# A change to a kernel

A Trainium2 kernel in raw Bass. Each change is traced through the code before it is run; then its result is given, and at the end why.

## The inputs

From the reference program:

~~~python
D_MODEL = 1024
BATCH = 1
SEQ = 128
DEPTH = 1
DEC_BATCH = 1
DEC_SEQ = 1024
PAST_LEN = 128
GRID_W = 64
N_HEADS = 8
QK_NOPE_DIM = 64
QK_ROPE_DIM = 32
V_HEAD_DIM = 64
QK_DIM = QK_NOPE_DIM + QK_ROPE_DIM
Q_LORA_RANK = 256
KV_LORA_RANK = 128
MLA_WIDTH = N_HEADS * V_HEAD_DIM
POOL_WIDTH = D_MODEL - MLA_WIDTH
POOL_WINDOWS = (2, 4, 8, 16)
N_POOL_GROUPS = len(POOL_WINDOWS)
POOL_GROUP = POOL_WIDTH // N_POOL_GROUPS
IN_COLS = Q_LORA_RANK + KV_LORA_RANK + QK_ROPE_DIM + POOL_WIDTH
D_FF = 4 * D_MODEL
Q_BLOCK = 128
ROPE_THETA = 10000.0
AXIS_ROPE = QK_ROPE_DIM // 2
N_FREQ = AXIS_ROPE // 2
EPS = 1e-6
ATTN_SCALE = 1.0 / math.sqrt(QK_DIM)
kernel_name = "hybrid_mla_pool_dit_step"
_drawn_inputs = setup_inputs
def setup_inputs(seed: int = 0) -> dict:
    key = jax.random.key(seed)
    ks = jax.random.split(key, 24)
    f = jnp.float32
    nrm = lambda k, shape, s: jax.random.normal(k, shape, f) * s
    return {
        'x_prompt': nrm(ks[0], (BATCH, SEQ, D_MODEL), 1.0),
        'x_sample': nrm(ks[1], (DEC_BATCH, DEC_SEQ, D_MODEL), 1.0),
        'cache_ckv': nrm(ks[2], (DEC_BATCH, DEPTH, PAST_LEN, KV_LORA_RANK), 1.0),
        'cache_krope': nrm(ks[3], (DEC_BATCH, DEPTH, PAST_LEN, QK_ROPE_DIM), 1.0),
        'c': nrm(ks[4], (DEC_BATCH, D_MODEL), 1.0),
        'c_ctx': nrm(ks[5], (D_MODEL,), 1.0),
        'w_ada': nrm(ks[6], (DEPTH, D_MODEL, 6 * D_MODEL), 0.5 * D_MODEL ** -0.5),
        'b_ada': nrm(ks[7], (DEPTH, 6 * D_MODEL), 0.1),
        'norm1': 1.0 + nrm(ks[8], (DEPTH, D_MODEL), 0.05),
        'w_in': nrm(ks[9], (DEPTH, D_MODEL, IN_COLS), D_MODEL ** -0.5),
        'q_norm': 1.0 + nrm(ks[10], (DEPTH, Q_LORA_RANK), 0.05),
        'w_qb': nrm(ks[11], (DEPTH, Q_LORA_RANK, N_HEADS * QK_DIM), Q_LORA_RANK ** -0.5),
        'kv_norm': 1.0 + nrm(ks[12], (DEPTH, KV_LORA_RANK), 0.05),
        'w_kvb': nrm(ks[13], (DEPTH, KV_LORA_RANK, N_HEADS * (QK_NOPE_DIM + V_HEAD_DIM)), KV_LORA_RANK ** -0.5),
        'w_pool': nrm(ks[14], (DEPTH, N_POOL_GROUPS, POOL_GROUP, POOL_GROUP), POOL_GROUP ** -0.5),
        'pool_scale': 1.0 + nrm(ks[15], (DEPTH, POOL_WIDTH), 0.05),
        'w_o': nrm(ks[16], (DEPTH, D_MODEL, D_MODEL), D_MODEL ** -0.5),
        'norm2': 1.0 + nrm(ks[17], (DEPTH, D_MODEL), 0.05),
        'w1': nrm(ks[18], (DEPTH, D_MODEL, D_FF), D_MODEL ** -0.5),
        'w2': nrm(ks[19], (DEPTH, D_FF, D_MODEL), D_FF ** -0.5),
        'final_norm': 1.0 + nrm(ks[20], (D_MODEL,), 0.05),
    }
def setup_inputs(seed=0):
    import zlib
    import numpy as np
    out = dict(_drawn_inputs(seed))
    spreads = {}
    factors = {'cache_ckv': 8.0, 'cache_krope': 8.0, 'q_norm': 8.0, 'pool_scale': 5.434, 'norm2': 3.567}
    for name, (base, spread) in spreads.items():
        noise = np.random.default_rng([zlib.crc32(name.encode()), seed]).standard_normal(out[name].shape)
        drawn = base * np.exp(spread * noise) if base else spread * noise
        out[name] = __import__('jax').numpy.asarray(drawn.astype(out[name].dtype))
    for name, factor in factors.items():
        out[name] = (out[name] * factor).astype(out[name].dtype)
    return out
~~~

## The kernel

This version passes the check below. Parts that the changes do not touch are left out, as marked.

~~~python
from contextlib import ExitStack
import concourse.bass as bass
import numpy as np
from concourse import mybir
F32 = mybir.dt.float32
F32R = mybir.dt.float32r
BF16 = mybir.dt.bfloat16
ACT = mybir.ActivationFunctionType
ALU = mybir.AluOpType
AX_X = mybir.AxisListType.X
AX_XY = mybir.AxisListType.XY
P = 128
D = 1024
DC = D // P
LAT = 1024
LT = LAT // P
# ... lines 17 to 19 left out
NTOK = T * P
NKEY = LAT + 2 * P
LKEY = LAT + P
H = 8
NOPE, ROPE, VD = 64, 32, 64
QK = NOPE + ROPE
QL, KVL = 256, 128
POOLW = 512
G = 4
WINDOWS = (2, 4, 8, 16)
EDGE = max(WINDOWS) // 2
# ... lines 31 to 33 left out
BLK = 3
# ... lines 35 to 39 left out
WH = 2 * P + NOPE
# ... lines 41 to 44 left out
def key_col(t):
    return {CTX: LKEY, CACHE: LAT}.get(t, t * P)
# ... lines 47 to 56 left out
def build(nc, a):
    with ExitStack() as whole:
        sb, sem = memory(nc, whole), signals(nc, whole)
        k = Kept()
        k.banks = whole.enter_context(nc.psum_tensor("bank", [P, 8, 512], F32))
        k.bank = [k.banks[:, i, :] for i in range(8)]
# ... lines 63 to 78 left out
        with ExitStack() as ab:
            sb = memory(nc, ab)
            k.qnT = [sb(f"qnT{x}", [P, 2, NTOK], F32R) for x in "hl"]
            k.ckvT = [sb(f"ckvT{x}", [P, NKEY], F32R) for x in "hl"]
            k.krT = sb("krT", [P, NKEY])
# ... lines 84 to 86 left out
            k.attn = sbr("attn", [P, H * VD // P, NTOK])
# ... lines 88 to 101 left out
class Modulation:
# ... lines 103 to 118 left out
    def high(self, act, n):
# ... lines 120 to 122 left out
        self.nc.scalar.activation(self.parts[0][:, n % self.np, :], self.raw[:, n % self.nr, :],
                                  ACT.Copy).then_inc(self.hi_done, 1)
    def low(self, eng, n, c):
        cut = slice(c * 512, (c + 1) * 512)
        eng.wait_ge(self.hi_done, n + 1)
        eng.tensor_tensor(self.parts[1][:, n % self.np, cut], self.raw[:, n % self.nr, cut],
                          self.parts[0][:, n % self.np, cut].bitcast(F32), ALU.subtract).then_inc(self.ready[c], 1)
# ... lines 130 to 138 left out
def project_phase(nc, a, k):
    with ExitStack() as ctx:
        sb, sem = memory(nc, ctx), signals(nc, ctx)
        bank = k.bank
# ... lines 143 to 193 left out
        def main_band(t, g):
            variant = {0: 0, LT - 1: 2, CTX: 3}.get(t, 1)
            return bandr[:, (4 * g + variant) * P:(4 * g + variant + 1) * P]
        def pool_bank(t):
            return {LT - 1: bank[0], CTX: bank[1]}.get(t, bank[7])
        def side_band(g, after):
            at = 4 * G * P + (2 * g + after) * EDGE
            return bandr[:, at:at + EDGE]
        with nc.Block() as block:
# ... lines 203 to 257 left out
            def _(pool):
                def split_lo(n):
# ... lines 260 to 263 left out
                    else:
                        pool.wait_ge(raw_hi, sum(x[3] is not None for x in staged[:n + 1]))
                        nc.gpsimd.tensor_tensor(lo, wraw[:, n % 2, 0:w], hi.bitcast(F32), ALU.subtract).then_inc(raw_done, 1)
                def gate_context(r):
                    v = g1_acc[:, r // 4, 1, :]
                    pool.wait_ge(g1_lat, 2 * r + 2)
                    for c in range(2):
                        at = DC + 2 * (r % 4) + c
                        nc.gpsimd.tensor_scalar(g1_raw[:, c, :], g1_raw[:, c, :], k.sf[:, at:at + 1], None, ALU.mult).then_inc(g1_ctx, 1)
# ... lines 273 to 297 left out
            def _(act):
# ... lines 299 to 313 left out
                def projected(t):
# ... lines 315 to 318 left out
                    nc.scalar.activation(us[0][:, t % 4, :], pu[:, 0:POOLW], ACT.Copy).then_inc(u_hi, 1)
                    if t >= 1:
                        act.wait_ge(sm_ready, t)
                    nc.scalar.activation(pf[:, :], pa[:, 0:PA], ACT.Copy).then_inc(pf_ready, 1)
# ... lines 323 to 329 left out
                def small_hi(t, n):
                    act.wait_ge(smT_ready, n + 1)
                    at = key_col(t)
                    s = bank[6]
                    if t != CACHE:
                        for c in range(2):
                            nc.scalar.activation(k.qnT[0][:, c, t * P:(t + 1) * P], s[:, c * P:(c + 1) * P], ACT.Copy,
                                                 scale=k.cols[:, C_QN + c:C_QN + c + 1])
                    gain = 1.0 if t == CACHE else k.cols[:, C_KVN:C_KVN + 1]
                    nc.scalar.activation(k.ckvT[0][:, at:at + P], s[:, 2 * P:3 * P], ACT.Copy, scale=gain)
                    nc.scalar.activation(k.krT[NOPE:QK, at:at + P], s[0:ROPE, 3 * P:4 * P], ACT.Copy).then_inc(sm_hi, 1)
                def split_hi(n):
# ... lines 342 to 345 left out
                    nc.scalar.activation(hi, wraw[:, n % 2, 0:w], ACT.Copy).then_inc(raw_hi, 1)
                def pooled_high(t):
# ... lines 348 to 350 left out
                    nc.scalar.activation(pT[0][:, :], pooled[:, :], ACT.Copy).then_inc(pooled_hi, 1)
                def mixed(t):
                    act.wait_ge(mix_ready, t + 1)
                    for g in range(G):
                        op = nc.scalar.activation(k.mixT[:, g, t * P:(t + 1) * P], pool_bank(t)[:, g * P:(g + 1) * P], ACT.Copy,
# ... lines 356 to 388 left out
            def _(dve):
# ... lines 390 to 395 left out
                def h_split(t):
# ... lines 397 to 401 left out
                    nc.vector.tensor_tensor(hT[1][:, t % 2, :], hf[:, :], hT[0][:, t % 2, :].bitcast(F32),
                                            ALU.subtract).then_inc(h_ready, 1)
                def projected(t):
                    pu = bank[3 + 2 * (t % 2)]
                    dve.wait_ge(u_hi, t + 1)
                    nc.vector.tensor_tensor(us[1][:, t % 4, :], pu[:, 0:POOLW], us[0][:, t % 4, :].bitcast(F32),
                                            ALU.subtract).then_inc(u_ready, 1)
# ... lines 409 to 425 left out
                def small_lo(t, n):
                    dve.wait_ge(sm_hi, n + 1)
                    at = key_col(t)
                    s = bank[6]
                    if t != CACHE:
                        for c in range(2):
                            cut = slice(t * P, (t + 1) * P)
                            nc.vector.scalar_tensor_tensor(k.qnT[1][:, c, cut], s[:, c * P:(c + 1) * P],
                                                           k.cols[:, C_QN + c:C_QN + c + 1],
                                                           k.qnT[0][:, c, cut].bitcast(F32), ALU.mult, ALU.subtract)
                    gain = 1.0 if t == CACHE else k.cols[:, C_KVN:C_KVN + 1]
                    nc.vector.scalar_tensor_tensor(k.ckvT[1][:, at:at + P], s[:, 2 * P:3 * P], gain,
                                                   k.ckvT[0][:, at:at + P].bitcast(F32), ALU.mult,
                                                   ALU.subtract).then_inc(sm_done, 1)
                def pooled_split(t):
                    variant = {0: 0, LT - 1: 2, CTX: 3}.get(t, 1)
# ... lines 442 to 447 left out
                    nc.vector.tensor_tensor(pT[1][:, :], pooled[:, :], pT[0][:, :].bitcast(F32), ALU.subtract).then_inc(pooled_ready, 1)
                def gate_latent(r):
                    v = g1_acc[:, r // 4, 0, :]
                    dve.wait_ge(g1_loaded, 16 * (r + 1))
                    for c in range(2):
                        at = 2 * (r % 4) + c
                        if r or c:
                            dve.wait_ge(g1_lat, 2 * r + c)
                        if r % 4 == 0 and c == 0:
                            nc.vector.tensor_scalar(v, g1_raw[:, c, :], k.sf[:, at:at + 1], None, ALU.mult).then_inc(g1_lat, 1)
                        else:
                            nc.vector.scalar_tensor_tensor(v, g1_raw[:, c, :], k.sf[:, at:at + 1], v, ALU.mult, ALU.add).then_inc(g1_lat, 1)
                def gate_columns():
                    at = 2 * DC
                    dve.wait_ge(g1_filled, 1)
                    for j in range(2):
                        nc.vector.tensor_tensor(k.mod[:, at:at + DC, j], bank[5][:, 0:2 * DC].rearrange("p (c j) -> p c j", j=2)[:, :, j],
                                                k.cols[:, C_BADA + at:C_BADA + at + DC], ALU.add)
# ... lines 466 to 477 left out
                for j in range(2):
                    nc.vector.tensor_tensor(k.silu[:, :, 2 + j], sf[:, j * DC:(j + 1) * DC], k.silu[:, :, j].bitcast(F32),
                                            ALU.subtract).then_inc(silu_done, 1)
# ... lines 481 to 622 left out
def attention_phase(nc, a, k):
    with ExitStack() as ctx:
        sb, sem = memory(nc, ctx), signals(nc, ctx)
        bank = k.bank
        V = sb("V", [P, LT + 2, H, 2 * VD], F32R)
        kT = [[sb(f"kT{x}{j}", [P, NKEY], F32R) for x in "hl"] for j in range(2)]
        qT = [[sb(f"qT{x}{j}", [P, NTOK], F32R) for x in "hl"] for j in range(2)]
        wh = [[sb(f"wh{x}{j}", [P, WH], F32R) for x in "hl"] for j in range(2)]
        ropeq = sb("ropeq", [P, NTOK])
# ... lines 632 to 639 left out
        with ExitStack() as early:
            sbe = memory(nc, early)
            wv = [sbe(f"wv{x}", [P, H * VD], F32R) for x in "hl"]
            wvr = sbe("wvr", [P, H * VD])
        out_l, cout_l = sb("out_l", [VD, 512]), sb("cout_l", [VD, P])
        ada_raw, acc = sb("ada_raw", [P, 2, 512]), [sb(f"ada_acc{j}", [P, 512]) for j in range(2)]
        prod = k.krT[:, 0:1024].rearrange("p (a b) -> p a b", a=2)
        tabq_loaded, wv_loaded = sem("tabq_loaded"), sem("wv_loaded")
        kr_doubled, setup_hi, setup_ready = sem("kr_doubled"), sem("setup_hi"), sem("setup_ready")
        wh_hi, wh_ready = sem("wh_hi"), sem("wh_ready")
        setup_filled, setup_freed, v_hi = sem("setup_filled"), sem("setup_freed"), sem("v_hi")
        side_filled, side_freed = sem("side_filled"), sem("side_freed")
        tabq_set, q_turned = sem("tabq_set"), sem("q_turned")
        q_nope, q_hi, q_lo, k_hi = sem("q_nope"), sem("q_hi"), sem("q_lo"), sem("k_hi")
        s_filled, nm_ready, p_exp, rs_ready, out_sum = sem("s_filled"), sem("nm_ready"), sem("p_exp"), sem("rs_ready"), sem("out_sum")
        ada_loaded, ada_lat, ada_prod, ada_ctx = sem("ada_loaded"), sem("ada_lat"), sem("ada_prod"), sem("ada_ctx")
        mod_filled, mod_read = sem("mod_filled"), sem("mod_read")
        t_filled, t_hi, t_lo, pv_done = sem("t_filled"), sem("t_hi"), sem("t_lo"), sem("pv_done")
        out_low = sem("out_low")
        c_filled, c_nm, c_exp, c_ready, c_high, c_low = (sem("c_filled"), sem("c_nm"), sem("c_exp"), sem("c_ready"),
                                                         sem("c_high"), sem("c_low"))
        NU = H * LT
        NPAIR = NU // 2
        KI = (LKEY // P + 1) // 2
        LAST = NU + 4
        NV = LT + 2
        KCUT = ((0, 512), (512, 1024), (1024, NKEY))
        SIDE_AT = {0: ("k", 0), 1: ("q", 0), 3: ("k", 1), 4: ("q", 1), 5: ("k", 2), 7: ("q", 2)}
        NADA = 16
        ADA0 = 3 * DC
# ... lines 670 to 675 stand in the diff
            mine = [(m - 1, 1), (m - 1, 2)] if odd else [(m - 2, 3), (m - 2, 4), (m - 1, 0)]
            return [KI * p + i for p, i in mine if 0 <= p < NPAIR]
        def values_of(u):
            m, odd = divmod(u, 2)
            mine = [(m - 2, 3), (m - 2, 4)] if odd else [(m - 2, 0), (m - 2, 1), (m - 2, 2)]
            return [KI * p + i for p, i in mine if 0 <= p < NPAIR]
        def width(i):
            return 512 if i % KI < KI - 1 else 256
        def half_read(u):
            n, off = divmod(u - 7, 4)
            return n if off == 0 and 0 <= n < NPAIR // 2 else None
        def side_of(u):
            h, x = divmod(u, LT)
            if x in SIDE_AT:
                kind, c = SIDE_AT[x]
                return (kind, 3 * (h + 1) + c) if h + 1 < H else None
            n = (u - 6) // 4
            return ("spread", n) if 0 <= n < NPAIR // 2 else None
        def side_read(what, n):
            return sum(x[0] != "q" for x in sides[:side_place[what, n] + 1])
        sides = [side_of(u) for u in range(LAST) if u >= 0 and side_of(u)]
# ... lines 697 to 702 stand in the diff
            if u < NU and u % LT in CTX_AT:
                ring.append(("ctx_" + CTX_AT[u % LT], u // LT))
            if u in MOD_AT:
                ring.append(("mod", MOD_AT[u]))
        place = {item: n for n, item in enumerate(ring)}
        def ring_bank(what, i):
            return ring_banks[place[what, i] % 4]
        def ring_free(pe, what, i):
            n = place[what, i] - 4
            if n < 0:
                return
            kind, j = ring[n]
# ... lines 715 to 721 stand in the diff
            return 0 <= u < NU and CTX_AT.get(u % LT) == what
        with nc.Block() as block:
            @block.sync
            def _(sp):
                sp.dma_start(k.krT[QK:P, :], k.krT[NOPE:QK, :]).then_inc(kr_doubled, 16)
                sp.dma_start(wvr[:], a["w_v"]).then_inc(wv_loaded, 16)
                sp.dma_start(ropeq[NOPE:P, :], a["ropeq"]).then_inc(tabq_loaded, 16)
                for u in range(NU):
                    h = u // LT + 2
                    if u % LT == 0 and h < H:
                        sp.wait_ge(wh_ready, h - 1)
                        sp.dma_start(k.whr[h % 2][:, :], a["w_head"][h]).then_inc(k.head_loaded[h % 2], 16)
                    if u in ADA_AT:
                        r = ADA_AT[u]
                        if r:
                            sp.wait_ge(ada_lat, 2 * r)
                            sp.wait_ge(ada_prod, 2 * r)
                        else:
                            sp.wait_ge(setup_freed, 6 + NV)
                        sp.dma_start(ada_raw[:].rearrange("p a b -> p (a b)"), a["w_ada"][ADA0 + r]).then_inc(ada_loaded, 16)
            @block.gpsimd
            def _(pool):
                def split_head(h):
                    j = h % 2
                    pool.wait_ge(wh_hi, h + 1)
                    nc.gpsimd.tensor_tensor(wh[j][1][:, :], k.whr[j][:, :], wh[j][0][:, :].bitcast(F32),
                                            ALU.subtract).then_inc(wh_ready, 1)
                def turn_query(n):
                    f = qf[n % 2]
                    if n == 3:
                        pool.wait_ge(tabq_set, 1)
                    pool.wait_ge(q_nope, n + 1)
                    nc.gpsimd.tensor_tensor(f[:, :], f[:, :], ropeq[:, n % 3 * BN:(n % 3 + 1) * BN], ALU.mult).then_inc(q_turned, 1)
                def low_query(n):
                    h, c = divmod(n, 3)
                    cut = slice(c * BN, (c + 1) * BN)
                    pool.wait_ge(q_hi, n + 1)
                    nc.gpsimd.tensor_tensor(qT[h % 2][1][:, cut], qf[n % 2][:, :], qT[h % 2][0][:, cut].bitcast(F32),
                                            ALU.subtract).then_inc(q_lo, 1)
# ... lines 761 to 768 left out
                def ada_context(r):
                    pool.wait_ge(ada_loaded, 16 * (r + 1))
                    if r == 0:
                        pool.wait_ge(setup_ready, 3)
                    for c in range(2):
                        if r:
                            pool.wait_ge(ada_ctx, 2 * r - 1 + c)
                        at = DC + 2 * (r % 4) + c
                        nc.gpsimd.tensor_scalar(prod[:, c, :], ada_raw[:, c, :], k.sf[:, at:at + 1], None, ALU.mult).then_inc(ada_prod, 1)
                    if r % 4 == 0 and r:
                        pool.wait_ge(mod_filled, r // 4)
                    pool.wait_ge(ada_prod, 2 * r + 2)
                    if r % 4 == 0:
                        nc.gpsimd.tensor_tensor(acc[1][:, :], prod[:, 0, :], prod[:, 1, :], ALU.add).then_inc(ada_ctx, 2)
                        return
                    for c in range(2):
                        if c:
                            pool.wait_ge(ada_ctx, 2 * r + 1)
                        nc.gpsimd.tensor_tensor(acc[1][:, :], acc[1][:, :], prod[:, c, :], ALU.add).then_inc(ada_ctx, 1)
                def normalise_ctx(h):
                    pool.wait_ge(c_exp, h + 1)
                    nc.gpsimd.tensor_tensor(crs[:, :], csum[:, :], k.minus[:, :], ALU.pow).then_inc(c_ready, 1)
# ... lines 791 to 799 stand in the diff
                        inverse_sum(u - 1)
                    if ctx_now(u - 1, "scores"):
                        g = (u - 1) // LT
                        normalise_ctx(g)
                    side = side_of(u - 2) if u >= 2 else None
                    if side and side[0] == "q":
                        low_query(side[1])
                    side = side_of(u - 1) if u else None
                    if side and side[0] == "q":
                        turn_query(side[1])
                    if u < NU and s == 7 and h + 2 < H:
                        split_head(h + 2)
                    if u in ADA_AT:
                        ada_context(ADA_AT[u])
            @block.scalar
            def _(act):
                def split_head(h):
                    j = h % 2
                    act.wait_ge(k.head_loaded[j], 16 * (h // 2 + 1))
                    nc.scalar.activation(wh[j][0][:, :], k.whr[j][:, :], ACT.Copy).then_inc(wh_hi, 1)
                def nope_query(n, b):
                    if n >= 2:
                        act.wait_ge(q_lo, n - 1)
                    nc.scalar.activation(qf[n % 2][0:NOPE, :], b[0:NOPE, 0:BN], ACT.Copy).then_inc(q_nope, 1)
                def read_query(n):
                    if n >= 2:
                        act.wait_ge(q_lo, n - 1)
                    nc.scalar.activation(qf[n % 2][:, :], ring_bank("q", n)[:, 0:BN], ACT.Copy).then_inc(q_nope, 1)
                def high_query(n):
                    h, c = divmod(n, 3)
                    if h == 0:
                        act.wait_ge(setup_freed, 4 + c)
                        act.wait_ge(q_nope, n + 1)
                    else:
                        act.wait_ge(q_turned, n - 2)
                    nc.scalar.activation(qT[h % 2][0][:, c * BN:(c + 1) * BN], qf[n % 2][:, :], ACT.Copy).then_inc(q_hi, 1)
                def high_key(n, b):
                    h, c = divmod(n, 3)
                    lo, hi = KCUT[c]
                    nc.scalar.activation(kT[h % 2][0][0:NOPE, lo:hi], b[0:NOPE, 0:hi - lo], ACT.Copy).then_inc(k_hi, 1)
# ... lines 840 to 844 left out
                    if u >= 4:
                        act.wait_ge(t_filled, KI * ((u - 4) // 2) + KI)
                    for part, (lo, hi) in enumerate(((0, 2), (2, 3))):
                        nc.scalar.activation(prow[:, s, lo * BN:hi * BN].rearrange("p (a b) -> p a b", b=BN), scores_in[:, lo:hi, :],
                                             ACT.Exp, bias=nm[:, s:s + 1], scale=SCALE,
                                             accum_out=psum[:, u % 8, part:part + 1]).then_inc(p_exp, 1)
                def exponent_ctx(h):
                    act.wait_ge(c_nm, 2 * h + 2)
                    if h:
                        act.wait_ge(c_filled, 3 * h - 1)
                    nc.scalar.activation(crow[:, :], ring_bank("ctx_scores", h)[:, 0:P], ACT.Exp, bias=cnm[:, 0:1], scale=SCALE,
                                         accum_out=csum[:, 0:1]).then_inc(c_exp, 1)
                def high(i):
                    act.wait_ge(t_filled, i + 1)
                    if i >= 3:
# ... lines 860 to 885 stand in the diff
                    if side and side[0] != "spread":
                        act.wait_ge(side_filled, side_place[side] + 1)
                        if side[0] == "q":
                            read_query(side[1])
                        else:
                            high_key(side[1], ring_bank("k", side[1]))
                    side = side_of(u - 2) if u >= 2 else None
                    if side and side[0] == "q":
                        high_query(side[1])
                    if u < NU and s == 6 and h + 2 < H:
                        split_head(h + 2)
                    if ctx_now(u - 1, "scores"):
                        g = (u - 1) // LT
                        exponent_ctx(g)
                    if ctx_now(u - 1, "turn"):
# ... lines 901 to 904 left out
                        nc.scalar.activation(chi[:, :], ring_bank("ctx_turn", g)[:, 0:P], ACT.Copy).then_inc(c_high, 1)
                    if ctx_now(u - 1, "values"):
                        g = (u - 1) // LT
                        act.wait_ge(c_filled, 3 * g + 3)
                        if g:
                            act.wait_ge(c_low, 2 * g)
                        nc.scalar.activation(cout_l[:, :], ring_bank("ctx_values", g)[VD:P, 0:P], ACT.Copy).then_inc(c_high, 1)
                    n = half_read(u)
                    if n is not None:
# ... lines 914 to 916 left out
                        nc.scalar.activation(out_l[:, :], pv_bank[VD:P, :], ACT.Copy).then_inc(out_low, 1)
# ... lines 918 to 920 left out
            def _(dve):
                def turn_query(n, b, freed):
                    cut = slice(n % 3 * BN, (n % 3 + 1) * BN)
                    dve.wait_ge(q_nope, n + 1)
                    nc.vector.tensor_tensor(qf[n % 2][NOPE:P, :], b[NOPE:P, 0:BN], ropeq[NOPE:P, cut], ALU.mult).then_inc(freed, 1)
                def low_key(n, b, freed):
# ... lines 927 to 929 left out
                    nc.vector.tensor_tensor(kT[h % 2][1][0:NOPE, lo:hi], b[0:NOPE, 0:hi - lo],
                                            kT[h % 2][0][0:NOPE, lo:hi].bitcast(F32), ALU.subtract).then_inc(freed, 1)
                def low(i):
                    n = width(i)
                    dve.wait_ge(t_hi, i + 1)
                    nc.vector.tensor_tensor(plo[i % 3][:, 0:n], ring_bank("turn", i)[:, 0:n], phi[i % 3][:, 0:n].bitcast(F32),
                                            ALU.subtract).then_inc(t_lo, 1)
# ... lines 937 to 943 left out
                def maximum_ctx(h):
                    dve.wait_ge(c_filled, 3 * h + 1)
                    nc.vector.tensor_reduce(cmx[:, :], ring_bank("ctx_scores", h)[:, 0:P], AX_X, ALU.max).then_inc(c_nm, 1)
                    dve.wait_ge(c_nm, 2 * h + 1)
                    nc.vector.tensor_scalar(cnm[:, :], cmx[:, :], -SCALE, None, ALU.mult).then_inc(c_nm, 1)
                def ada_latent(r):
                    dve.wait_ge(ada_loaded, 16 * (r + 1))
                    if r % 4 == 0 and r:
                        dve.wait_ge(mod_filled, r // 4)
                    for c in range(2):
                        at = 2 * (r % 4) + c
                        if r or c:
                            dve.wait_ge(ada_lat, 2 * r + c)
                        if r % 4 == 0 and c == 0:
                            nc.vector.tensor_scalar(acc[0][:, :], ada_raw[:, c, :], k.sf[:, at:at + 1], None, ALU.mult).then_inc(ada_lat, 1)
                        else:
                            nc.vector.scalar_tensor_tensor(acc[0][:, :], ada_raw[:, c, :], k.sf[:, at:at + 1], acc[0][:, :], ALU.mult,
                                                           ALU.add).then_inc(ada_lat, 1)
                def modulation(g):
                    at = ADA0 + 4 * g
                    b = ring_bank("mod", g)[:, 0:8].rearrange("p (c j) -> p c j", j=2)
                    dve.wait_ge(mod_filled, g + 1)
# ... lines 966 to 990 stand in the diff
                        g = (u - 1) // LT
                        maximum_ctx(g)
                    if u < NU:
                        maximum(u)
                    for i in turns(u - 1)[2:]:
                        low(i)
                    n = half_read(u)
                    if n is not None:
                        row, q0 = n // 2 % 2 * VD, n % 2 * 512
                        dve.wait_ge(out_low, n + 1)
                        nc.vector.tensor_tensor(out_l[:, :], pv_bank[0:VD, :], out_l[:, :], ALU.add).then_inc(out_sum, 1)
                        dve.wait_ge(side_filled, side_place["spread", n] + 1)
                        dve.wait_ge(out_sum, n + 1)
                        nc.vector.tensor_tensor(k.attn[row:row + VD, n // 4, q0:q0 + 512], ring_bank("spread", n)[0:VD, :], out_l[:, :],
                                                ALU.mult).then_inc(side_freed, 1)
                    side = side_of(u - 1) if u else None
                    if side and side[0] == "k":
                        dve.wait_ge(side_filled, side_place[side] + 1)
                        low_key(side[1], ring_bank("k", side[1]), side_freed)
                    if u in ADA_AT:
                        ada_latent(ADA_AT[u])
                    if u - 1 in MOD_AT:
                        modulation(MOD_AT[u - 1])
                    if ctx_now(u - 1, "turn"):
                        g = (u - 1) // LT
                        dve.wait_ge(c_high, 2 * g + 1)
                        nc.vector.tensor_tensor(clo[:, :], ring_bank("ctx_turn", g)[:, 0:P], chi[:, :].bitcast(F32),
                                                ALU.subtract).then_inc(c_low, 1)
                    if ctx_now(u - 1, "values"):
                        g = (u - 1) // LT
                        row = g % 2 * VD
                        dve.wait_ge(c_high, 2 * g + 2)
                        nc.vector.tensor_tensor(k.attn[row:row + VD, g // 2, LAT:NTOK], ring_bank("ctx_values", g)[0:VD, 0:P],
                                                cout_l[:, :], ALU.add).then_inc(c_low, 1)
            @block.tensor
            def _(pe):
# ... lines 1027 to 1032 left out
                            op = nc.tensor.matmul(b[:, 0:BN], wh[h % 2][x][:, d * P:(d + 1) * P], k.qnT[y][:, d, cut],
                                                  start=i == 0, stop=i == 5)
                            i += 1
                    op.then_inc(filled, 1)
                def project_key(n, b, filled):
                    h, c = divmod(n, 3)
                    lo, hi = KCUT[c]
                    if c == 0:
                        pe.wait_ge(wh_ready, h + 1)
                    for i, (x, y) in enumerate(((0, 0), (0, 1), (1, 0))):
                        op = nc.tensor.matmul(b[0:NOPE, 0:hi - lo], wh[h % 2][x][:, 2 * P:WH], k.ckvT[y][:, lo:hi],
                                              start=i == 0, stop=i == 2)
                    op.then_inc(filled, 1)
                def scores(u):
                    h, t = divmod(u, LT)
# ... lines 1048 to 1053 stand in the diff
                            pe.wait_ge(side_freed, side_read("k", 3 * h + 2))
                    if t % BLK == 0:
                        pe.wait_ge(q_lo, 3 * h + t // BLK + 1)
                    for c in range(3):
                        if u and c != 1:
                            pe.wait_ge(p_exp, 2 * u - 1 + c // 2)
                        for i, (x, y) in enumerate(((0, 0), (0, 1), (1, 0))):
                            op = nc.tensor.matmul(bank[c][:, 0:BN], qT[j][x][:, t * P:(t + 1) * P], kT[j][y][:, c * BN:(c + 1) * BN],
                                                  start=i == 0, stop=i == 2)
                        if c:
                            op.then_inc(s_filled, 1)
                def turn(i):
                    g, n = divmod(i, KI)
                    b = ring_bank("turn", i)
                    if n == 0:
                        pe.wait_ge(p_exp, 4 * g + 4)
                    ring_free(pe, "turn", i)
                    for m in range(width(i) // 256):
                        for r in range(2):
                            at = (2 * n + m) * P
                            op = nc.tensor.transpose(b[:, (2 * m + r) * P:(2 * m + r + 1) * P], prow[:, (2 * g + r) % 4, at:at + P], k.ident[:, :])
                    op.then_inc(t_filled, 1)
                def values(i):
                    g, n = divmod(i, KI)
                    h, at = g // 4, g % 2 * 256
                    pe.wait_ge(t_lo, i + 1)
                    if n == 0 and g % 2 == 0 and g:
                        pe.wait_ge(out_sum, g // 2)
                    for m in range(width(i) // 256):
                        for r, p in enumerate((phi, plo)):
                            op = nc.tensor.matmul(pv_bank[:, at:at + 256], V[:, 2 * n + m, h, :], p[i % 3][:, m * 256:(m + 1) * 256],
                                                  start=n == 0 and m == 0 and r == 0, stop=n == KI - 1 and r == 1)
                    op.then_inc(pv_done, 1)
                def spread(n):
                    pe.wait_ge(rs_ready, 8 * n + 8)
                    for i in range(4):
                        x = (4 * n + i) % 8
                        op = nc.tensor.matmul(ring_bank("spread", n)[0:VD, i * P:(i + 1) * P], rs[:, x:x + 1].to_broadcast([P, VD]), k.ident[:, :],
                                              start=True, stop=True)
                    op.then_inc(side_filled, 1)
                def modulation(g):
                    b = ring_bank("mod", g)
                    pe.wait_ge(ada_lat, 8 * g + 8)
                    pe.wait_ge(ada_ctx, 8 * g + 8)
                    ring_free(pe, "mod", g)
# ... lines 1099 to 1103 left out
                def scores_ctx(h):
                    b, j = ring_bank("ctx_scores", h), h % 2
                    pe.wait_ge(q_lo, 3 * h + 3)
                    ring_free(pe, "ctx_scores", h)
                    for i, (x, y) in enumerate(((0, 0), (0, 1), (1, 0))):
                        op = nc.tensor.matmul(b[:, 0:P], qT[j][x][:, LAT:NTOK], kT[j][y][:, LKEY:NKEY], start=i == 0, stop=i == 2)
                    op.then_inc(c_filled, 1)
                def turn_ctx(h):
                    pe.wait_ge(c_ready, 2 * h + 2)
                    ring_free(pe, "ctx_turn", h)
                    nc.tensor.transpose(ring_bank("ctx_turn", h)[:, 0:P], crow[:, :], k.ident[:, :]).then_inc(c_filled, 1)
                def values_ctx(h):
                    b = ring_bank("ctx_values", h)
                    pe.wait_ge(c_low, 2 * h + 1)
                    ring_free(pe, "ctx_values", h)
                    nc.tensor.matmul(b[:, 0:P], V[:, LT + 1, h, :], chi[:, :], start=True, stop=False)
                    nc.tensor.matmul(b[:, 0:P], V[:, LT + 1, h, :], clo[:, :], start=False, stop=True).then_inc(c_filled, 1)
                for c in range(3):
                    project_key(c, bank[3 + c], setup_filled)
                for c in range(3):
                    n = c + 3
# ... lines 1125 to 1145 stand in the diff
                        for i in now:
                            turn(i)
                        for i in values_of(u):
                            values(i)
                        for i in last:
                            turn(i)
                    else:
                        for i in values_of(u):
                            values(i)
                        for i in now:
                            turn(i)
                    side = side_of(u)
                    if side:
                        ring_free(pe, *side)
                        if side[0] == "q":
                            project_query(side[1], ring_bank(*side), side_filled)
                        elif side[0] == "k":
                            project_key(side[1], ring_bank(*side), side_filled)
                        else:
                            spread(side[1])
                    if u < NU and s in CTX_AT:
                        {"scores": scores_ctx, "turn": turn_ctx, "values": values_ctx}[CTX_AT[s]](h)
                    if u in MOD_AT:
                        modulation(MOD_AT[u])
# ... lines 1170 to 1174 left out
def turn_half(nc, pe, k, n, out):
    t, q = divmod(n, 2)
    pe.wait_ge(k.xn_ready, t + 1)
    for c in range(4):
        at = (4 * q + c) * P
        op = nc.tensor.transpose(out[:, c * P:(c + 1) * P], k.xn[:, t % 2, at:at + P], k.ident[:, :])
# ... lines 1181 to 1192 left out
def split_half(nc, dve, k, n):
    t, q = divmod(n, 2)
    h, at = k.h2[t // BLK % 2], t % BLK * P
    hi, lo = (x[:, 4 * q:4 * q + 4, at:at + P] for x in h)
# ... lines 1197 to 1200 left out
    nc.vector.tensor_tensor(lo, v, hi.bitcast(F32), ALU.subtract).then_inc(k.h_ready, 1)
# ... lines 1202 to 1206 left out
def read_gate(nc, act, gate, out, ready, done, n):
    act.wait_ge(ready, n + 1)
    for i in range(2):
        op = nc.scalar.activation(gate[:, i * 512:(i + 1) * 512], out[i][:, :], ACT.Copy)
    op.then_inc(done, 1)
def output_phase(nc, a, k):
    with ExitStack() as ctx:
        sb, sem = memory(nc, ctx), signals(nc, ctx)
        bank = k.bank
# ... lines 1216 to 1230 left out
        with nc.Block() as block:
# ... lines 1232 to 1240 left out
            def _(pool):
                def mixer(t):
# ... lines 1243 to 1248 left out
                    nc.gpsimd.tensor_tensor(v[1], k.mixT[:, :, cut], v[0].bitcast(F32), ALU.subtract).then_inc(m_ready, 1)
# ... lines 1250 to 1265 left out
            def _(act):
                def turned(t):
                    if t >= 2:
                        act.wait_ge(out_ready, t - 1)
                    nc.scalar.activation(aT[0][:, t % 2, :, :], k.attn[:, :, t * P:(t + 1) * P], ACT.Copy).then_inc(a_hi, 1)
                turned(0)
                for n in range(DC):
                    act.wait_ge(wo_loaded[n % NW], 16 * (n // NW + 1))
                    nc.scalar.activation(wo[0][:, n, :], wor[n % NW], ACT.Copy).then_inc(wo_hi, 1)
# ... lines 1275 to 1288 left out
            def _(dve):
                def turned(t):
                    dve.wait_ge(a_hi, t + 1)
                    nc.vector.tensor_tensor(aT[1][:, t % 2, :, :], k.attn[:, :, t * P:(t + 1) * P], aT[0][:, t % 2, :, :].bitcast(F32),
                                            ALU.subtract).then_inc(a_ready, 1)
# ... lines 1294 to 1297 left out
                for n in range(DC):
                    dve.wait_ge(wo_hi, n + 1)
                    nc.vector.tensor_tensor(wo[1][:, n, :], wor[n % NW], wo[0][:, n, :].bitcast(F32),
                                            ALU.subtract).then_inc(wo_ready, 1)
# ... lines 1302 to 1346 left out
def mlp_phase(nc, a, k):
    with ExitStack() as ctx:
        sb, sem = memory(nc, ctx), signals(nc, ctx)
        bank = k.bank
# ... lines 1351 to 1374 left out
        NADA = 8
# ... lines 1376 to 1378 left out
        def ada_at(b, n):
            return n // 2 if b == 0 and n < 2 * NADA and n % 2 == 0 else None
# ... lines 1381 to 1383 left out
        with nc.Block() as block:
            @block.sync
            def _(sp):
# ... lines 1387 to 1397 left out
                for i in range(1, FC // 4):
                    for j in range(4):
# ... lines 1400 to 1403 left out
                        if n >= 5 and n % 2 == 1 and n // 2 - 1 < NADA:
# ... lines 1405 to 1412 left out
            def _(pool):
                for i in range(GATES):
                    for c in range(4):
                        at = C_BADA + ADA0 + 4 * (i // 2) + c
                        op = nc.gpsimd.tensor_scalar(gate_part(i)[:, c * P:(c + 1) * P], k.ident[:, :], k.cols[:, at:at + 1], None, ALU.mult)
# ... lines 1418 to 1437 left out
            def _(act):
                def split_hi(m, slot, rslot, use):
                    act.wait_ge(loaded[m][rslot], use)
                    nc.scalar.activation(w[m][slot][0][:, :], raw[m][rslot][:, :], ACT.Copy).then_inc(w_hi[m], 1)
# ... lines 1442 to 1444 left out
                def step(b, i, j, first=False, half=None, part=None):
# ... lines 1446 to 1451 left out
                    if part is not None:
                        act.wait_ge(gate_ready, part + 1)
                        nc.scalar.activation(gate_part(part), bank[7 - s][:, :], ACT.Copy).then_inc(gate_done, 1)
# ... lines 1455 to 1458 left out
                    nc.scalar.activation(rT[s][0][:, :], sq[s][:, :], ACT.Copy).then_inc(r_hi, 1)
                    split_hi(1, 1 - s, (j + 1) % 4, 16 * i + 16 * ((FC // 4) * b + (j + 1) // 4 + 1))
                def last_step(g):
# ... lines 1462 to 1466 left out
                    nc.scalar.activation(rT[s][0][:, :], sq[s][:, :], ACT.Copy).then_inc(r_hi, 1)
# ... lines 1468 to 1495 left out
            def _(dve):
                def split_lo(m, slot, rslot, n):
                    dve.wait_ge(w_hi[m], n + 1)
                    nc.vector.tensor_tensor(w[m][slot][1][:, :], raw[m][rslot][:, :], w[m][slot][0][:, :].bitcast(F32),
                                            ALU.subtract).then_inc(w_ready[m], 1)
                def step(b, i, j, w1_too=True, w2_too=True):
# ... lines 1502 to 1508 left out
                    nc.vector.tensor_tensor(rT[s][1][:, :], sq[s][:, :], rT[s][0][:, :].bitcast(F32), ALU.subtract).then_inc(r_ready, 1)
                    if w2_too:
                        split_lo(1, 1 - s, (j + 1) % 4, g + 1)
                def ada(r):
# ... lines 1513 to 1515 left out
                    for c in range(2):
                        at = 2 * (r % 4) + c
                        for j in range(2):
# ... lines 1519 to 1522 left out
                            nc.vector.scalar_tensor_tensor(v, ada_raw[:, c, :], k.sf[:, j * DC + at:j * DC + at + 1], v, ALU.mult,
# ... lines 1524 to 1639 left out
def pool_tables():
# ... lines 1641 to 1644 left out
    for g, w in enumerate(WINDOWS):
# ... lines 1646 to 1651 left out
        at = 4 * G * P + 2 * g * EDGE
        for t in range(EDGE):
            for s in range(P):
                if s - P >= t - w // 2:
                    bands[s, at + t] = 1.0
                if s + P < P - EDGE + t + w // 2:
                    bands[s, at + EDGE + t] = 1.0
    return bands, np.broadcast_to(inv.reshape(4, 1, G * P), (4, P, G * P))
def kernel(x_prompt, x_sample, cache_ckv, cache_krope, c, c_ctx, w_ada, b_ada, norm1, w_in, q_norm, w_qb,
# ... lines 1661 to 1671 left out
    wq = ar(w_qb)[0].reshape(2, P, H, QK)
    wq = np.concatenate([wq, wq[..., NOPE:][..., swap]], -1).transpose(2, 1, 0, 3).reshape(H, P, 2 * P)
    wkv = ar(w_kvb)[0].reshape(P, H, NOPE + VD)
# ... lines 1675 to 1677 left out
    arrays = {
# ... lines 1679 to 1684 left out
        "w_head": np.concatenate([wq, wkv[:, :, :NOPE].transpose(1, 0, 2)], -1),
        "w_v": wkv[:, :, NOPE:].reshape(P, H * VD),
# ... lines 1687 to 1690 left out
        "ropeq": np.concatenate([np.concatenate([cos, one]).T, np.concatenate([sin, zero]).T], 0),
# ... lines 1692 to 1707 left out
~~~

## The check

Each version is built for the chip and then run in the instruction-level simulator with its race detector on. The run must end, and the outputs must be finite and agree with the reference within bounds. A version can fail by a data race, a semaphore race, a deadlock, NaN or inf, wrong values, a read of memory that it has not written, or a refusal by the build. The simulator fills memory that was never written with NaN and refuses most reads of bytes that still belong to an earlier tile.

## Change 1, to the kernel above

~~~diff
--- before.py
+++ after.py
@@ -670,6 +670,7 @@
         ADA_AT = {2 + 15 * r // 4: r for r in range(NADA)}
         MOD_AT = {15 * g + 16: g for g in range(NADA // 4)}
         CTX_AT = {3: "scores", 5: "turn", 7: "values"}
+        V_AT = {0: range(0, 4), 1: range(4, 8), 2: range(8, NV)}
         scores_in, pv_bank, ring_banks = k.banks[:, 0:3, 0:BN], bank[6], (bank[3], bank[4], bank[5], bank[7])
         def turns(u):
             m, odd = divmod(u, 2)
@@ -697,6 +698,7 @@
         side_place = {item: n for n, item in enumerate(sides)}
         ring = []
         for u in range(LAST):
+            ring += [("v", v) for v in V_AT.get(u, ())]
             ring += [("turn", i) for i in turns(u)]
             if side_of(u):
                 ring.append(side_of(u))
@@ -715,7 +717,7 @@
             if kind in ("k", "spread"):
                 pe.wait_ge(side_freed, side_read(kind, j))
                 return
-            freed, value = {"turn": (t_lo, j + 1), "q": (q_nope, j + 1), "ctx_scores": (c_exp, j + 1), "ctx_turn": (c_low, 2 * j + 1),
+            freed, value = {"v": (setup_freed, 7 + j), "turn": (t_lo, j + 1), "q": (q_nope, j + 1), "ctx_scores": (c_exp, j + 1), "ctx_turn": (c_low, 2 * j + 1),
                             "ctx_values": (c_low, 2 * j + 2), "mod": (mod_read, 2 * j + 2)}[kind]
             pe.wait_ge(freed, value)
         def ctx_now(u, what):
@@ -791,9 +793,9 @@
                     pool.wait_ge(c_ready, 2 * h + 1)
                     nc.gpsimd.tensor_scalar(crow[:, :], crow[:, :], crs[:, 0:1], None, ALU.mult).then_inc(c_ready, 1)
                 split_head(0)
-                split_head(1)
                 for c in range(3):
                     low_query(c)
+                split_head(1)
                 for u in range(NU + 1):
                     h, s = divmod(u, LT)
                     if u:
@@ -860,26 +862,28 @@
                         act.wait_ge(pv_done, i - 2)
                     n = width(i)
                     nc.scalar.activation(phi[i % 3][:, 0:n], ring_bank("turn", i)[:, 0:n], ACT.Copy).then_inc(t_hi, 1)
+                def high_rope(j):
+                    act.wait_ge(kr_doubled, 16)
+                    nc.scalar.activation(kT[j][0][NOPE:P, :], k.krT[NOPE:P, :], ACT.Copy).then_inc(setup_hi, 1)
                 split_head(0)
-                split_head(1)
-                act.wait_ge(wv_loaded, 16)
-                nc.scalar.activation(wv[0][:, :], wvr[:, :], ACT.Copy).then_inc(setup_hi, 1)
-                act.wait_ge(kr_doubled, 16)
-                for j in range(2):
-                    nc.scalar.activation(kT[j][0][NOPE:P, :], k.krT[NOPE:P, :], ACT.Copy).then_inc(setup_hi, 1)
+                high_rope(0)
                 for c in range(3):
                     act.wait_ge(setup_filled, c + 1)
                     high_key(c, bank[3 + c])
+                act.wait_ge(wv_loaded, 16)
+                nc.scalar.activation(wv[0][:, :], wvr[:, :], ACT.Copy).then_inc(setup_hi, 1)
                 for c in range(3):
                     act.wait_ge(setup_filled, c + 4)
                     nope_query(c, bank[3 + (c + 3) % 5])
                     high_query(c)
-                for v in range(NV):
-                    act.wait_ge(setup_filled, 6 + v + 1)
-                    nc.scalar.activation(V[:, v, :, 0:VD], bank[3 + (6 + v) % 5].rearrange("p (h d) -> p h d", h=H),
-                                         ACT.Copy).then_inc(v_hi, 1)
+                high_rope(1)
+                split_head(1)
                 for u in range(LAST):
                     h, s = divmod(u, LT)
+                    for v in V_AT.get(u - 1, ()):
+                        act.wait_ge(setup_filled, 6 + v + 1)
+                        nc.scalar.activation(V[:, v, :, 0:VD], ring_bank("v", v).rearrange("p (h d) -> p h d", h=H),
+                                             ACT.Copy).then_inc(v_hi, 1)
                     for i in turns(u - 1):
                         high(i)
                     side = side_of(u - 1) if u else None
@@ -966,25 +970,27 @@
                     for j in range(2):
                         nc.vector.tensor_tensor(k.mod[:, at:at + 4, j], b[:, :, j], k.cols[:, C_BADA + at:C_BADA + at + 4],
                                                 ALU.add).then_inc(mod_read, 1)
-                dve.wait_ge(setup_hi, 1)
-                nc.vector.tensor_tensor(wv[1][:, :], wvr[:, :], wv[0][:, :].bitcast(F32), ALU.subtract).then_inc(setup_ready, 1)
-                for j in range(2):
-                    dve.wait_ge(setup_hi, j + 2)
+                def low_rope(j):
+                    dve.wait_ge(setup_hi, 2 * j + 1)
                     nc.vector.tensor_tensor(kT[j][1][NOPE:P, :], k.krT[NOPE:P, :], kT[j][0][NOPE:P, :].bitcast(F32),
                                             ALU.subtract).then_inc(setup_ready, 1)
-                dve.wait_ge(tabq_loaded, 16)
-                nc.vector.memset(ropeq[0:NOPE, :], 1.0).then_inc(tabq_set, 1)
+                low_rope(0)
                 for c in range(3):
                     low_key(c, bank[3 + c], setup_freed)
+                dve.wait_ge(setup_hi, 2)
+                nc.vector.tensor_tensor(wv[1][:, :], wvr[:, :], wv[0][:, :].bitcast(F32), ALU.subtract).then_inc(setup_ready, 1)
+                dve.wait_ge(tabq_loaded, 16)
                 for c in range(3):
                     dve.wait_ge(setup_filled, c + 4)
                     turn_query(c, bank[3 + (c + 3) % 5], setup_freed)
-                for v in range(NV):
-                    dve.wait_ge(v_hi, v + 1)
-                    nc.vector.tensor_tensor(V[:, v, :, VD:2 * VD], bank[3 + (6 + v) % 5].rearrange("p (h d) -> p h d", h=H),
-                                            V[:, v, :, 0:VD].bitcast(F32), ALU.subtract).then_inc(setup_freed, 1)
+                low_rope(1)
+                nc.vector.memset(ropeq[0:NOPE, :], 1.0).then_inc(tabq_set, 1)
                 for u in range(LAST):
                     h, s = divmod(u, LT)
+                    for v in V_AT.get(u - 1, ()):
+                        dve.wait_ge(v_hi, v + 1)
+                        nc.vector.tensor_tensor(V[:, v, :, VD:2 * VD], ring_bank("v", v).rearrange("p (h d) -> p h d", h=H),
+                                                V[:, v, :, 0:VD].bitcast(F32), ALU.subtract).then_inc(setup_freed, 1)
                     for i in turns(u - 1)[:2]:
                         low(i)
                     if ctx_now(u - 1, "scores"):
@@ -1048,6 +1054,8 @@
                     j = h % 2
                     if t == 0:
                         pe.wait_ge(k_hi, 3 * h + 3)
+                        if h < 2:
+                            pe.wait_ge(setup_ready, 2 * h + 1)
                         if h == 0:
                             pe.wait_ge(setup_freed, 3)
                         else:
@@ -1125,21 +1133,23 @@
                     if n >= 5:
                         pe.wait_ge(setup_freed, n - 4)
                     project_query(c, bank[3 + n % 5], setup_filled)
-                pe.wait_ge(setup_ready, 1)
-                for v in range(NV):
-                    n = 6 + v
+                def project_value(v):
                     at = key_col({LT: CACHE, LT + 1: CTX}.get(v, v))
-                    pe.wait_ge(setup_freed, n - 4)
+                    ring_free(pe, "v", v)
                     for i, (x, y) in enumerate(((0, 0), (0, 1), (1, 0))):
-                        op = nc.tensor.matmul(bank[3 + n % 5], k.ckvT[x][:, at:at + P], wv[y][:, :], start=i == 0, stop=i == 2)
+                        op = nc.tensor.matmul(ring_bank("v", v), k.ckvT[x][:, at:at + P], wv[y][:, :], start=i == 0, stop=i == 2)
                     op.then_inc(setup_filled, 1)
-                pe.wait_ge(setup_ready, 3)
                 for u in range(LAST):
                     h, s = divmod(u, LT)
                     if u < NU:
                         scores(u)
                     if u == 0:
+                        pe.wait_ge(setup_freed, 6)
+                        pe.wait_ge(setup_ready, 2)
+                    if u == 4:
                         pe.wait_ge(setup_freed, 6 + NV)
+                    for v in V_AT.get(u, ()):
+                        project_value(v)
                     now, last = turns(u), []
                     if u % 2 == 0:
                         now, last = now[:-1] if u < NU + 2 else now, now[-1:] if u < NU + 2 else []
~~~

### Trace

1. The diff hunk by hunk.
- `V_AT = {0: range(0, 4), 1: range(4, 8), 2: range(8, NV)}` gives ten value projections to units 0, 1 and 2.
- `ring` gains ("v", v) items ahead of the turns, over banks 3, 4, 5, 7.
- `ring_free` gains kind "v", with `(setup_freed, 7 + j)`.
- Pool: `split_head(1)` moves behind the three `low_query` calls.
- Scalar: wh split 0, `high_rope(0)`, keys, wv, queries, `high_rope(1)`, wh split 1. The V copies move into the loop under `V_AT.get(u - 1, ())`, reading `ring_bank("v", v)`.
- Vector: `low_rope(0)`, keys, wv low, queries, `low_rope(1)`, ropeq memset. The V low halves move into the loop, also under u - 1.
- `scores`: a new wait `setup_ready >= 2 * h + 1` for h < 2.
- Tensor: `project_value` is called in the loop. `setup_freed >= 6` and `setup_ready >= 2` are waited for at u = 0, and `6 + NV` at u = 4.

2. Setup counts. On ScalarE `setup_hi` goes 1 (kT[0] rope), 2 (wv), 3 (kT[1] rope). VectorE waits `2 * j + 1`, that is 1 and 3, and 2 for wv. Its `setup_ready` goes 1, 2, 3 in the same order. `scores` at h = 0 needs 1 and at h = 1 needs 3, which are the two low_rope increments. wv needs 2. The numbers match what they guard.

3. Is `prod`, which lies over k.krT columns 0 to 1023, written before the rope reads end? `ada_context(0)` holds `pool.wait_ge(setup_ready, 3)`. The third increment is on `low_rope(1)`, which itself waited for `high_rope(1)`. Every krT reader shown is finished by then.

4. Startup progress.
- Pool's `low_query(0..2)` needs `q_hi`, and ScalarE's `nope_query(2)` needs `q_lo >= 1`. Pool now reaches that after `split_head(0)` alone.
- `split_head(1)` on Pool waits `wh_hi >= 2`, which ScalarE gives after `high_rope(1)`. ScalarE needs nothing from it.
- ScalarE's `high_query(c)` waits `setup_freed >= 4 + c`, which comes from three `low_key` and then `turn_query` c. VectorE's wv low half sits between them and needs only `setup_hi >= 2`, which ScalarE issues before its queries.

No cycle there.

5. Ring places by hand. u = 0: v0..v3 at 0..3, ("k",3) at 4. u = 1: turns(1) is empty, so v4..v7 at 5..8 and ("q",3) at 9. u = 2: v8 at 10, v9 at 11, then turns from 12.
- v0 takes bank[3]. Setup used banks 3 to 7 in rotation, and `pe.wait_ge(setup_freed, 6)` says all six setup groups were read by VectorE. VectorE's low key and the query turn follow the ScalarE reads through `kT[..][0]` and `q_nope`, so both readers are covered.
- ("k",3) at 4 frees v0: `setup_freed >= 7`, VectorE's first V at its u = 1.
- v7 at place 8 frees place 4, ("k",3): a side_freed wait met by `low_key` at VectorE's u = 1. VectorE's u = 1 needs `maximum(1)`, whose scores(1) were issued before the V projections of u = 1. It proceeds.
- v9 at place 11 frees place 7, v6: `setup_freed >= 13`, VectorE at the start of its u = 2.

The tensor queue can therefore issue v8 and v9.

6. Who needs the full `setup_freed` count of 6 + NV? LT = 8, so NV = 10 and the count is 16. Increments: 3 from `low_key`, 3 from `turn_query`, 10 from V low halves. The sync engine, at the u in ADA_AT with r = 0, has `sp.wait_ge(setup_freed, 6 + NV)` before it issues the DMA that increments `ada_loaded`. `ADA_AT = {2 + 15 * r // 4: r ...}` gives 2 for r = 0, then 5, 9, 13. So the first load is tied to u = 2.

7. Does any engine wait for that load before it has made its share of the 16? VectorE by hand:
- u = 0: `V_AT.get(-1, ())` is empty, then `maximum(0)`. setup_freed is 6.
- u = 1: V 0..3, setup_freed 10. `maximum(1)`, then low_key for ("k",3).
- u = 2: V 4..7, setup_freed 14. `maximum(2)`. Then `if u in ADA_AT: ada_latent(ADA_AT[u])`, with u = 2, calls `ada_latent(0)`, whose first line is `dve.wait_ge(ada_loaded, 16 * (r + 1))`, that is 16.
- u = 3: V 8 and 9 would follow, for setup_freed 15 and 16.

VectorE stops at u = 2 with setup_freed at 14. The sync engine's load waits for 16. The missing two increments stand behind VectorE's own wait in its own instruction stream.

8. Can anything else raise either counter? `ada_loaded` is incremented only by the sync engine's `a["w_ada"]` DMA, in a block printed in full. `setup_freed` is passed to `low_key` and `turn_query` only in VectorE's setup; in the loop `low_key` gets `side_freed`. Otherwise only the V low half has it. Lines 927 to 929 in `low_key` are left out, yet the total of 16 matches the constant 6 + NV. The sync engine reaches the wait freely: its u = 0 transfer needs only `wh_ready >= 1`. The overview page of the Trainium skill says each engine has its own instruction stream and that engines synchronize only through semaphores; nothing lets V 8 pass the blocked wait. Before the change all ten V halves preceded VectorE's loop, so 16 was there before `ada_latent(0)`.

9. The remaining places. Pool at u = 2 waits on the same `ada_loaded` and stops too. The tensor queue would stop by u = 4 at `6 + NV`. The reuse of wv and wvr bytes by ada_raw is ordered behind `setup_freed` 16, so that risk closes by the very wait that is not met.

10. Weighing. Banks, ring order, rope counts and krT reuse hold. The cycle is VectorE `ada_loaded >= 16`, sync `setup_freed >= 16`, VectorE V 8 and 9 at u = 3. It depends on no timing and is met on every schedule. The forecast is a deadlock early in the attention phase.

Verdict before the run: it deadlocks (chance of passing: 2 in 100).

### Result

The version deadlocked.

~~~text
DeadlockException: Deadlock detected!
simulate(): machine quiescent with 40 timeline(s) still parked — deadlock:
  core 0 I-2167: parked on SemWait { wait: SyncWait { sync_type: semaphore, id: 167, ant_name: Some("setup_freed"), wait_mode: sem_ge_imm, wait_value: Some(16), wait_reg: None }, receive_overhead_ns: 0 }
  core 0 I-2247: parked on SemWait { wait: SyncWait { sync_type: semaphore, id: 182, ant_name: Some("ada_loaded"), wait_mode: sem_ge_imm, wait_value: Some(16), wait_reg: None }, receive_overhead_ns: 8 }
  core 0 I-2887: parked on SemWait { wait: SyncWait { sync_type: semaphore, id: 178, ant_name: Some("nm_ready"), wait_mode: sem_ge_imm, wait_value: Some(12), wait_reg: None }, receive_overhead_ns: 8 }
  core 0 I-3991: parked on SemWait { wait: SyncWait { sync_type: semaphore, id: 182, ant_name: Some("ada_loaded"), wait_mode: sem_ge_imm, wait_value: Some(16), wait_reg: None }, receive_overhead_ns: 7 }
[cut]
~~~

## Trying a fix

Step 7 found this fault: the parked `setup_freed` wait for 16 is the sync engine's, and the `ada_loaded` waits for 16 fit `ada_latent(0)` and `ada_context(0)`. The repair must place load 0's consumers no earlier than unit 3, behind VectorE's last V halves.

~~~diff
--- before.py
+++ after.py
@@ -668,5 +668,5 @@
         NADA = 16
         ADA0 = 3 * DC
-        ADA_AT = {2 + 15 * r // 4: r for r in range(NADA)}
+        ADA_AT = {3 + 15 * r // 4: r for r in range(NADA)}
         MOD_AT = {15 * g + 16: g for g in range(NADA // 4)}
         CTX_AT = {3: "scores", 5: "turn", 7: "values"}
~~~

At u = 3 VectorE runs V 8 and 9 first, so `setup_freed` reaches 16 before `ada_latent(0)`. The later rounds move by one unit: rounds 3, 7, 11 and 15 fall at 14, 29, 44 and 59, before `MOD_AT` 16, 31, 46 and 61, and rounds 4, 8 and 12 follow the previous modulation. The `sp` guard stays. The remaining risk is a hidden race in the moved V work or in left-out lines; the printed waits order it. Chance of passing: 88 in 100.

The patched version passed the check.

The pass confirms that starting at unit 3 breaks the cycle; nothing was run on a chip. The patch cures the fault and keeps the moved V work, but starts every round of `ADA_AT` one unit later; `MOD_AT` stays. "The repair must place" is too strong. By the printed lines the sync engine could instead wait for `setup_filled` to reach `6 + NV`, since those matmuls are the last readers of wv.

## Why change 1 failed

An engine may not wait, directly or through other engines, for an increment that stands later in its own stream. This comes from the code and the Trainium skill's overview page: each engine has its own instruction stream, joined to the others by semaphores only. Before the change all ten V halves preceded VectorE's loop, which protected these lines. A chip would hang too.

The trace in hindsight. The forecast was right. Step 7 decided it, and step 8 showed that no other increment exists. One sentence of step 9 is false: TensorE does not stop at u = 4 at `6 + NV`. It stops at u = 3 at the latest, in `turn(2)`, whose ring place 14 frees place 10, v8, and so waits for `setup_freed >= 15` while the count stays at 14. The forecast does not rest on it. Which engine owns the parked `nm_ready` wait of 12 rests on left-out lines. By the printed order VectorE had run V 4 to 7 and `maximum(2)` when it parked in `ada_latent(0)`, so the failing run got past the bank closures that step 5 lists, but it stopped too early to test step 9's memory reuse. The patched version keeps both as they were, with the sync engine's wait unchanged, and its pass supports them. No second fault showed.

To carry over. When setup work is moved into a software-pipelined loop, recount every wait on the counts of that work, and check that no engine waits, directly or through other engines, for an increment that it makes only later in its own stream.
